# A change to a kernel

A Trainium2 kernel in raw Bass. Each change is traced through the code before it is run; then its result is given, and at the end why.

## The inputs

From the reference program:

~~~python
D_MODEL = 1024
BATCH = 1
SEQ = 512
DEPTH = 2
N_META = 16
H_A = 4
QK_NOPE = 128
QK_ROPE = 64
V_DIM = 128
Q_LORA = 256
KV_LORA = 128
ROPE_THETA = 10000.0
Q_BLOCK = 128
H_B = 8
N_B = 64
RW = H_B * N_B
DECAY_LORA = 64
AAA_LORA = 64
GATE_LORA = 128
VRES_LORA = 32
RWKV_GN_EPS = 64e-5
MIX = H_A * V_DIM + RW
MLA_COLS = Q_LORA + KV_LORA + QK_ROPE
RWKV_COLS = 3 * RW + 2 * DECAY_LORA + 2 * AAA_LORA + GATE_LORA
IN_COLS = MLA_COLS + RWKV_COLS
N_GROUPS = 4
EXPERTS_PER_GROUP = 8
N_EXPERTS = N_GROUPS * EXPERTS_PER_GROUP
TOP_K = 2
E_HID = 256
MOE_BLOCK = 128
DN_ALPHA = (2 * DEPTH) ** 0.25
DN_BETA = (8 * DEPTH) ** -0.25
LN_EPS = 1e-5
RMS_EPS = 1e-6
DEPTH_2 = 1
CTX_LEN = 256
GRID_W = 64
HEAD_DIM = 64
BRANCH_WIDTH = 512
N_BRANCH = 3
A_HEADS = 8
A_KV_HEADS = 2
WINDOW = 128
B_HEADS = 8
B_KV_HEADS = 2
C_HEADS = 4
C_DK = 128
C_DV = 128
CHUNK = 64
BLOCK = 128
D_FF = 2816
CONV_W = 3
AXIS_ROPE_DIM = HEAD_DIM // 2
N_MOD = 6
EPS = 1e-6
NEG_BIG = -1e30
def setup_inputs(seed=0):
    out = dict(first_inputs(seed))
    for name, value in second_inputs(seed + 1).items():
        if name != "x":
            out[name + "_2"] = value
    return out
def setup_inputs(seed=0):
    import zlib
    import numpy as np
    out = dict(_drawn_inputs(seed))
    spreads = {}
    factors = {'mla_q_norm': 7.266,
     'mla_kv_norm': 4.391,
     'mla_out_norm': 6.364,
     'rwkv_w2': 3.988,
     'rwkv_k_k': 8.0,
     'rwkv_k_a': 4.52,
     'rwkv_gn_g': 8.0,
     'rwkv_gn_b': 8.0,
     'rwkv_v0': 2.859,
     'moe_b_group': 8.0,
     'moe_b_expert': 8.0,
     'ctx_2': 4.554,
     'b_mod_2': 2.849,
     'norm_mix_2': 7.13,
     'norm_ffn_2': 9.616,
     'sink_a_2': 8.0,
     'qn_b_2': 8.0,
     'kn_b_2': 8.0,
     'gn_c_2': 8.0,
     'b_dw_2': 22.762}
    for name, (base, spread) in spreads.items():
        noise = np.random.default_rng([zlib.crc32(name.encode()), seed]).standard_normal(out[name].shape)
        drawn = base * np.exp(spread * noise) if base else spread * noise
        out[name] = jnp.asarray(drawn.astype(out[name].dtype))
    for name, factor in factors.items():
        out[name] = (out[name] * factor).astype(out[name].dtype)
    return out
~~~

## The kernel

This version passes the check below. Parts that the changes do not touch are left out, as marked.

~~~python
from contextlib import ExitStack
import numpy as np
import concourse.bass as bass
from concourse import mybir
P = 128
D = 1024
KD = D // P
SEQ, META = 512, 16
T = SEQ + META
TC = 88
NC1 = T // TC
HT = T // 2
# ... lines 13 to 15 left out
H_B, N_B = 8, 64
RW = H_B * N_B
RT = RW // P
# ... lines 19 to 37 left out
WC = 48
# ... lines 39 to 44 left out
LT, CT = SEQ // P, CTX // P
# ... lines 46 to 73 left out
class Chain:
    def __init__(self, eng, sem):
        self.eng, self.sem, self.n = eng, sem, 0
    def mark(self, ins):
        ins.then_inc(self.sem, 1)
        self.n += 1
    def __call__(self, ins):
        self.mark(ins)
        self.eng.wait_ge(self.sem, self.n)
    def sync(self):
        self.eng.wait_ge(self.sem, self.n)
class Kernel:
    def __init__(self, nc):
        self.nc = nc
# ... lines 88 to 103 stand in the diff
        self.i = k.stages
        k.stages += 1
        self.sems = [k.pool_sems[n] if n in k.pool_sems else
                     self.stack.enter_context(k.nc.semaphore(f"{n}_{self.i}")) for n in self.names]
        self.block = k.nc.Block()
# ... lines 109 to 119 stand in the diff
                        sp.sem_clear(s)
                @clear.scalar
                def _(act):
                    for s in sems[1::4]:
                        act.sem_clear(s)
                @clear.vector
                def _(dve):
                    for s in sems[2::4]:
                        dve.sem_clear(s)
                @clear.tensor
                def _(pe):
                    for s in sems[3::4]:
                        pe.sem_clear(s)
                if pool:
                    @clear.gpsimd
                    def _(gp):
                        for s in pool:
                            gp.dma_reset(range(s.num, s.num + 1))
                            gp.sem_clear(s)
        self.stack.__exit__(*exc)
def split2(ap):
    return ap.rearrange("p (a b) -> p a b", a=2)
def linear(k, name, strips, evac, on="vector", before=()):
    nc, ps = k.nc, k.ps
    tiles = [(s, key, outs) for s, (_, ts) in enumerate(strips) for key, outs in ts]
# ... lines 145 to 150 left out
        def _(sp):
            for s, (ld, _) in enumerate(strips):
                if s >= 2 and ld:
                    sp.wait_ge(product, upto[s - 2])
                for dst, src in ld:
                    sp.dma_start(dst, src).then_inc(landed[s % 2], 16)
# ... lines 157 to 187 left out
    for _ in range(n):
        pe.matmul(k.ps[:, 7, 0:512], lhsT=k.ident, rhs=k.h[:, 0, 0:512], start=True, stop=True)
def halves(pairs, rows=P):
# ... lines 191 to 194 left out
    nc, ps, cst = k.nc, k.ps, k.cst
# ... lines 196 to 236 left out
def prelude(k, a):
    nc, ps = k.nc, k.ps
    RING, WIDE = 6, 2048
# ... lines 240 to 249 left out
    with ExitStack() as tmp:
        def sb(name, shape, dt=F32):
            return k.sb(name, shape, dt, stack=tmp)
        rows = sb("rows", [TC, NC1, D])
# ... lines 254 to 259 left out
        c = sb("c_silu", [P, KD, 2])
        flat = sb("m_rows", [P, STRIPS, 512])
        ring = [sb(f"wmod{i}", [P, WIDE]) for i in range(RING)]
        mods_of = lambda s: 6 + s % 2
# ... lines 264 to 270 stand in the diff
            x_in, wmod_in = landed[0:NC1], landed[NC1:]
            @block.sync
            def _(sp):
                sp.dma_start(k.par2[:, :], a["par2"]).then_inc(par_in, 16)
                sp.dma_start(k.cst[:, :], a["k_cst"]).then_inc(par_in, 16)
                sp.dma_start(rows[0:META, 0, :], a["meta_tokens"]).then_inc(x_in[0], 16)
                sp.dma_start(rows[META:TC, 0, :], a["x"][0, 0:TC - META, :]).then_inc(x_in[0], 16)
# ... lines 278 to 280 left out
                sp.dma_start(k.ident, a["k_ident"]).then_inc(consts_in, 16)
                def stream(n):
# ... lines 283 to 285 left out
                    sp.dma_start(ring[n % RING][:, :], w[:, i, s * WIDE:(s + 1) * WIDE]
                                 ).then_inc(wmod_in[n % RING], 16)
                for n in range(RING):
                    stream(n)
                sp.dma_start(pos[:, META:T], a["positions"].to_broadcast([P, SEQ])).then_inc(pos_in, 16)
# ... lines 291 to 295 left out
                for half in (0, N_B):
                    at = slice(half, half + WC)
# ... lines 298 to 309 left out
            def _(gp):
                gp.iota(pos[:, 0:META], pattern=[[1, META]], base=-META, channel_multiplier=0).then_inc(pos_set, 1)
                gp.memset(k.level[:, :, :, :], 0).then_inc(blanked, 1)
                gp.memset(k.tri2[:, :, :, :], 0.0).then_inc(blanked, 1)
                gp.memset(k.eye2[:, :], 0.0).then_inc(blanked, 1)
                gp.memset(k.reset[:, :], 1.0).then_inc(blanked, 1)
                gp.wait_ge(blanked, 4)
                gp.memset(k.reset[:, 0:T].rearrange("p (c n) -> p c n", n=WC)[:, :, 0:1], 0.0)
                gp.memset(k.reset[:, T:T + 1], 0.0)
            @block.tensor
            def _(pe):
# ... lines 321 to 330 left out
                def turn_strip(s):
# ... lines 332 to 334 left out
                    for q in range(4):
                        for m in range(4):
                            at = 2 * (4 * s + m)
# ... lines 338 to 397 left out
            def _(dve):
# ... lines 399 to 425 left out
                b0 = COL2["b_mod"]
# ... lines 427 to 443 left out
    nc, ps = k.nc, k.ps
# ... lines 445 to 450 left out
        def _(dve):
            for q, (n, i, t) in enumerate(flat):
                dve.tensor_tensor(scratch[:, q, 0:cols], t, t, ALU.mult).then_inc(squared, 1)
            for n in range(len(parts)):
                dve.wait_ge(root, n + 1)
                dve.reciprocal(stat[:, n, 0:cols], stat[:, n, 0:cols]).then_inc(steps, 1)
# ... lines 457 to 471 left out
        def _(act):
            for n in range(len(parts)):
                act.wait_ge(summed, n + 1)
                act.activation(split2(stat[:, n, 0:cols]),
                               ps[:, 2 * (n % 4):2 * (n % 4) + 2, 0:half], ACT.Sqrt,
                               bias=k.eps(eps), scale=1.0 / width).then_inc(root, 1)
def rope(k, name, tiles, rot, cos, sin, tmp):
    nc, ps = k.nc, k.ps
# ... lines 480 to 483 left out
        def _(pe):
            for n, t in enumerate(tiles):
                if n >= 4:
                    pe.wait_ge(done, n - 3)
                for h in range(2):
                    last = pe.matmul(ps[:, 2 * (n % 4) + h, 0:half], lhsT=rot,
                                     rhs=t[:, h * half:(h + 1) * half], start=True, stop=True)
                last.then_inc(partner, 1)
        @block.vector
        def _(dve):
            chain = Chain(dve, steps)
            for n, t in enumerate(tiles):
                dve.wait_ge(partner, n + 1)
                chain(dve.tensor_tensor(split2(tmp[:, 0:cols]),
                                        ps[:, 2 * (n % 4):2 * (n % 4) + 2, 0:half], split2(sin),
                                        ALU.mult))
                chain(dve.tensor_tensor(t, t, cos, ALU.mult))
                dve.tensor_tensor(t, t, tmp[:, 0:cols], ALU.add).then_inc(done, 1)
                dve.wait_ge(done, n + 1)
def mix_in(k, a, li):
    nc, ps = k.nc, k.ps
# ... lines 505 to 508 left out
    with ExitStack() as tmp:
        def sb(name, shape):
            return k.sb(name, shape, stack=tmp)
# ... lines 512 to 533 left out
        with k.stage("par_in", "uq_in", "win_mla", "win_rest", "win_odd", "win_even", "rest_in", "lat_made", "lat_kept", "squared",
# ... lines 535 to 688 left out
            def _(act):
# ... lines 690 to 711 left out
                def keep(u):
                    x, at = u // 3, slice(u % 3 * TC, (u % 3 + 1) * TC)
# ... lines 714 to 800 left out
    nc, ps = k.nc, k.ps
    E, LOW = 64, 32
    with ExitStack() as tmp:
        def sb(name, shape):
            return k.sb(name, shape, stack=tmp)
# ... lines 806 to 974 left out
def rwkv(k, a, li):
    nc, ps = k.nc, k.ps
    r, key, v = (k.u[:, n * RT:(n + 1) * RT, :] for n in range(3))
    decay_in, rate_in, gate_in = (k.u[:, 3 * RT + n, :] for n in range(3))
    with ExitStack() as tmp:
        kk = k.sb("kk", [P, RT, T], stack=tmp)
        sig = [k.sb(f"sig{d}", [P, RT, T], stack=tmp) for d in range(2)]
        rate = [k.sb(f"rate{d}", [P, RT, T], stack=tmp) for d in range(2)]
# ... lines 983 to 988 left out
        k.early_in = [k.right.enter_context(nc.semaphore(f"early_in{n}")) for n in range(PRE)]
        mix_close(k, a, li, r, key, v, rate, sig, kk, y, gate_in)
def wkv(k, a, r, key, v, kk, sig, rate, y):
    nc, ps = k.nc, k.ps
    R = WC + N_B
    LAST = WLEVELS - 1
    CHAINS, STEPS, GAP, RING = 2 * WN, 16, 4, 4
    with ExitStack() as tmp:
        def sb(name, shape, dt=F32):
            return k.sb(name, shape, dt, stack=tmp)
        one_less = sb("one_less", [P, RT])
        state = [sb(f"state{d}", [P, RT, N_B]) for d in range(2)]
# ... lines 1001 to 1011 stand in the diff
        by = [[sb(f"by{b}{z}", [R, RT, 2, WC]) for z in range(RING)] for b in range(2)]
        inv = [sb(f"inv{z}", [P, 2, RT, WC]) for z in range(RING)]
        nt = [sb(f"nt{z}", [R, RT, WC]) for z in range(RING)]
        def chunk(c):
            i, d = c // 2, c % 2
            return WN - 1 - i if d else i
        def cut(t, c):
            return t[:, :, chunk(c) * WC:(chunk(c) + 1) * WC]
# ... lines 1020 to 1024 left out
        ROWS_OF = [slice(0, N_B), slice(N_B, P)]
        OWN = [slice(0, WC), slice(N_B, R)]
        OTHER = [slice(N_B, R), slice(0, WC)]
        def heads():
            for f in range(RT):
                for b in range(2):
                    yield f, b, ROWS_OF[b], OWN[b]
        def bank_a(c):
# ... lines 1033 to 1048 stand in the diff
                             a["k_zeros"][None, :, :].to_broadcast([ROWS // P, P, D])).then_inc(y_cleared, 16)
                sp.wait_ge(y_cleared, 16)
            @block.gpsimd
            def _(gp):
                chain = Chain(gp, pool)
# ... lines 1054 to 1096 stand in the diff
                    act.wait_ge(v_turned, n + 1)
                    act.activation(v_tok[:, 2 * n:2 * n + 2, :].rearrange("p c n -> p (c n)"),
                                   ps[0:R, n, :], ACT.Copy).then_inc(v_kept, 1)
                for c, p in woven():
# ... lines 1101 to 1107 stand in the diff
                        act.activation(e_pos[d][:, :, 1 - d:1 - d + WC], cut(sig[d], c), ACT.Exp,
                                       scale=-DECAY).then_inc(decays, 1)
                        if c >= RING:
                            act.wait_ge(state_kept, c - RING + 1)
                        end = 0 if d else WC - 1
                        act.activation(e_end[z][:, :, :], cut(sig[d], c)[:, :, end:end + 1], ACT.Exp,
                                       scale=-DECAY).then_inc(decays, 1)
                    elif p == 1:
                        for b, bank in enumerate((bank_b(c, 1), bank_a(c + 1))):
                            act.wait_ge(turned, 2 * c + b + 1)
                            act.activation(tok[z][:, b, :, :].rearrange("p f n -> p (f n)"),
                                           ps[0:R, bank, 0:RT * N_B], ACT.Copy).then_inc(tok_kept, 1)
                    elif 3 <= p < 13 and p % 2:
                        level = (p - 1) // 2
                        act.wait_ge(x_made[z], WLEVELS * n + level + 1)
                        act.activation(nt[z][:, :, :], ps[0:R, bank_a(c), 0:RT * WC].rearrange(
                            "p (f n) -> p f n", f=RT), ACT.Copy).then_inc(x_kept[z], 1)
                    elif p == 13:
                        act.wait_ge(right, c + 1)
                        act.activation(rn[d][:, :, :].rearrange("p f n -> p (f n)"),
                                       ps[0:R, bank_b(c, 0), 0:RT * N_B], ACT.Copy,
                                       scale=-1.0).then_inc(right_kept, 1)
# ... lines 1130 to 1136 stand in the diff
                for i in range(WN):
                    for f, b, hb, hw in heads():
                        last = pe.matmul(ps[OTHER[b], i // 2,
                                            (i % 2) * RW // 2 + f * N_B:(i % 2) * RW // 2 + (f + 1) * N_B],
                                         lhsT=v[hb, f, i * WC:(i + 1) * WC], rhs=k.ident[hb, hb],
                                         start=True, stop=True)
                    if i % 2 or i == WN - 1:
                        last.then_inc(v_turned, 1)
                pe.wait_ge(v_kept, (WN + 1) // 2)
                pe.wait_ge(cleared, 2)
                for c, p in woven():
                    z, d, n = c % RING, c % 2, c // RING
                    i = chunk(c)
                    a0, b0, b1 = bank_a(c), bank_b(c, 0), bank_b(c, 1)
                    if p == 1:
                        if c >= RING:
# ... lines 1153 to 1165 stand in the diff
                                last.then_inc(crossed, 1)
                        if c >= 3:
# ... lines 1168 to 1174 stand in the diff
                        pe.wait_ge(masked, 2 * c + 2)
                        for f, b, hb, hw in heads():
                            last = pe.matmul(ps[hw, a0, f * WC:(f + 1) * WC], lhsT=by[b][z][hw, f, 0, :],
                                             rhs=k.ident[hw, hw], start=True, stop=True)
                        last.then_inc(x_made[z], 1)
                    elif p < 13 and p % 2:
                        level = (p - 1) // 2
                        pe.wait_ge(grafted[z], WLEVELS * n + level)
# ... lines 1183 to 1185 left out
                        last.then_inc(x_made[z], 1)
                    elif 3 < p < 13:
                        level = (p - 2) // 2
                        pe.wait_ge(x_kept[z], LAST * n + level)
                        if level < LAST:
                            for f, b, hb, hw in heads():
                                pe.matmul(ps[hw, a0, f * WC:(f + 1) * WC], lhsT=inv[z][hw, 1, f, :],
                                          rhs=nt[z][hw, f, :], start=True, stop=True)
                        for f, b, hb, hw in heads():
                            last = pe.matmul(ps[hw, a0, (RT + f) * WC:(RT + f + 1) * WC], lhsT=nt[z][hw, f, :],
                                             rhs=inv[z][hw, 1, f, :], start=True, stop=True)
                        last.then_inc(y_made[z], 1)
                    elif p == 13:
                        pe.wait_ge(masked, 2 * min(c + 3, CHAINS))
# ... lines 1200 to 1212 stand in the diff
                        pe.wait_ge(right_kept, c + 1)
                        pe.wait_ge(grafted[z], WLEVELS * (n + 1))
                        for f, b, hb, hw in heads():
                            last = pe.matmul(ps[hw, b1, f * N_B:(f + 1) * N_B], lhsT=inv[z][hw, 1, f, :],
                                             rhs=rn[d][hw, f, :], start=True, stop=True)
# ... lines 1218 to 1232 stand in the diff
            def _(dve):
                chain = Chain(dve, steps)
                c0 = COL1["k_a"]
                dve.tensor_scalar(one_less[:, :], k.par1[:, c0:c0 + RT], -1.0, 1.0, ALU.mult,
                                  ALU.add).then_inc(cleared, 1)
                for d in range(2):
                    dve.memset(state[d][:, :, :], 0.0)
                    one = WC if d else 0
                    last = dve.memset(e_pos[d][:, :, one:one + 1], 1.0)
                last.then_inc(cleared, 1)
                dve.wait_ge(cleared, 2)
                for c, p in woven():
                    z, d, n = c % RING, c % 2, c // RING
                    a0, b0, b1 = bank_a(c), bank_b(c, 0), bank_b(c, 1)
                    if p == 0:
# ... lines 1248 to 1253 stand in the diff
                    elif p == 1:
                        for b, bank in enumerate((a0, b0)):
                            dve.wait_ge(crossed, 2 * c + b + 1)
                            dve.tensor_tensor(
                                by[b][z][:, :, :, :].rearrange("p f x n -> p f (x n)"),
                                ps[0:R, bank, 0:RT * 2 * WC].rearrange("p (f n) -> p f n", f=RT),
                                k.tri2[0:R, 2 * d + b, :, :].rearrange("p x n -> p (x n)")[:, None, :].to_broadcast(
                                    [R, RT, 2 * WC]), ALU.mult).then_inc(masked, 1)
                    elif p == 2:
# ... lines 1263 to 1269 left out
                        dve.wait_ge(x_made[z], WLEVELS * n + 1)
# ... lines 1271 to 1301 left out
def mix_close(k, a, li, r, key, v, rate, sig, kk, y, gate_in):
    nc, ps = k.nc, k.ps
    bonus, sq, s = sig[0], sig[1], kk
    with ExitStack() as tmp:
        def sb(name, shape):
            return k.sb(name, shape, stack=tmp)
# ... lines 1308 to 1321 left out
        def at(kind, n):
# ... lines 1323 to 1332 left out
            def _(sp):
                sp.dma_start(wt[:, 0:RT, 0:FIRST], w[:, 0:RT, 0:FIRST]).then_inc(att_w0, 16)
                sp.dma_start(wt[:, 0:RT, FIRST:D], w[:, 0:RT, FIRST:D]).then_inc(att_w1, 16)
                sp.dma_start(wt[:, RT:KD, :], w[:, RT:KD, :]).then_inc(y_w, 16)
                for n in range(SOON):
                    load_early(k, a, li, sp, n)
            @block.gpsimd
            def _(gp):
                gp.memset(sel[:, :, :], 0.0).then_inc(pool_steps, 1)
                gp.wait_ge(pool_steps, 1)
                for i in range(RT):
                    gp.tensor_copy(sel[:, i, 2 * i:2 * i + 2], k.ones_h[:, 0:P:N_B]).then_inc(sel_set, 1)
                for i in range(RT):
                    gp.tensor_copy(spread[:, i, :].rearrange("p (b n) -> p b n", b=2),
                                   k.ident[0:H_B, 2 * i:2 * i + 2, None].to_broadcast([H_B, 2, N_B])
                                   ).then_inc(spread_set, 1)
# ... lines 1349 to 1503 left out
    nc, ps = k.nc, k.ps
    with ExitStack() as tmp:
        def sb(name, shape, dt=F32):
            return k.sb(name, shape, dt, stack=tmp)
# ... lines 1508 to 1520 left out
def route(k, a, li, rt, gate, dest, slots, owner, turns_left):
    nc, ps = k.nc, k.ps
    def sb(name, shape, dt=F32):
        return k.sb(name, shape, dt, stack=rt)
    tri, iota = k.before, k.iota
    rows = sb("h_rows_sb", [TC, NC1, D])
    lg = sb("logits", [TC, NC1, NR])
    big = 1000.0
    gp = sb("g_prob", [TC, NC1, GROUPS])
    ep = sb("e_prob", [TC, NC1, PER_GROUP])
    t8 = sb("t8", [TC, NC1, PER_GROUP])
    one = sb("one", [TC, 8, NC1, 1])
    ohg = sb("oh_group", [TC, NC1, GROUPS])
    oh = [sb(f"oh{n}", [TC, NC1, PER_GROUP]) for n in range(2)]
    both = [sb(f"assigned{n}", [TC, NC1, EXPERTS]) for n in range(2)]
# ... lines 1536 to 1554 left out
    with k.stage("logits_made", "h_turned", "h_kept", "h_stored", "g_shifted", "g_exp", "e_shifted", "e_exp",
# ... lines 1556 to 1558 left out
        def wide(x, n):
            return x.to_broadcast([TC, NC1, n])
        @block.sync
        def _(sp):
            load_early(k, a, li, sp, SOON)
            for j in range(NC1):
                sp.wait_ge(kept, j + 1)
                sp.dma_start(k.h_rows[j * TC:(j + 1) * TC, :], rows[:, j, :]).then_inc(stored, 16)
                if j == 2:
                    load_early(k, a, li, sp, SOON + 1)
            for n in range(SOON + 2, PRE):
                load_early(k, a, li, sp, n)
            sp.wait_ge(stored, 16 * NC1)
        @block.gpsimd
        def _(gpo):
            gpo.memset(slots[:, NBLK:NBLK + 1], 0).then_inc(tail_set, 1)
        @block.tensor
        def _(pe):
            for j in range(NC1):
                of = slice(N_B * (2 * j // NC1), N_B * (2 * j // NC1) + NR)
                at = j % (NC1 // 2) * TC
# ... lines 1580 to 1713 left out
def experts(k, a, li, ex, slots, owner, turns_left, early, early_in):
    nc, ps = k.nc, k.ps
    Z = range(2)
    def sb(name, shape, dt=F32):
        return k.sb(name, shape, dt, stack=ex)
# ... lines 1719 to 1742 left out
    with k.stage("blank_set", "passed_gp", "passed_pe", "passed_act", *[f"{n}{z}" for n in names for z in Z],
                 also=early_in) as (block, blank_set, passed_gp, passed_pe, passed_act, *sems):
# ... lines 1745 to 1943 left out
def combine(k, cb, gate, dest):
    nc, ps = k.nc, k.ps
# ... lines 1946 to 1951 left out
    with k.stage(*landed_names, "first_weighted", "weighted", "summed", "meant", "squared", "rooted", "inverted",
                 "normed", "c_turned", "act_kept", "dve_kept", also=[k.h_back]) as (block, *sems):
        landed = sems[0:NC1]
        first, weighted, summed, meant, squared, rooted, inverted, normed, turned, act_kept, dve_kept = sems[NC1:]
# ... lines 1956 to 1960 left out
        def _(gp):
            for j in range(NC1):
                for n in range(2):
                    gp.indirect_dma_start(
                        out=y[:, j, n, :], out_offset=None, in_=k.y_rows[:, :],
                        in_offset=bass.IndirectOffsetOnAxis(ap=dest[:, n, j:j + 1].bitcast(U32), axis=0)
                    ).then_inc(landed[j], 16)
        @block.tensor
        def _(pe):
            for j in range(NC1):
                pe.wait_ge(normed, j + 1)
                if j >= 4:
                    pe.wait_ge(act_kept, j - 3)
                    pe.wait_ge(dve_kept, j - 3)
                for f in range(KD):
                    last = pe.transpose(ps[:, 2 * (j % 4) + f // 4, (f % 4) * TC:(f % 4 + 1) * TC],
                                        row(j)[:, f * P:(f + 1) * P], k.ident[0:TC, 0:TC])
                last.then_inc(turned, 1)
# ... lines 1979 to 2047 left out
    nc, ps = k.nc, k.ps
    x = [k.h[:, f, META:T] for f in range(KD)]
    w_in = a["w_in_2"][0].rearrange("(t p) n -> p t n", p=P)
# ... lines 2051 to 2078 left out
    nc, ps = k.nc, k.ps
    rows = k.sb("ctx_rows", [P, CT, D], stack=t)
# ... lines 2081 to 2089 left out
        def _(sp):
            sp.dma_start(rows[:, :, :], a["ctx_2"][0].rearrange("(j p) n -> p j n", p=P)
                         ).then_inc(ctx_landed, 16)
            for z in range(2):
                sp.dma_start(ring[0][:, :, 256 * z:256 * (z + 1)], w_in[:, :, 768 + 256 * z:1024 + 256 * z]
                             ).then_inc(ring_in[z], 16)
            for n, c0 in ((1, 1280), (0, 512)):
                sp.dma_start(ring[1][:, :, n * P:(n + 1) * P], w_in[:, :, c0:c0 + P]).then_inc(ring_in[2], 16)
# ... lines 2098 to 2116 left out
        def _(gp):
            gp.wait_ge(ctx_kept, CT)
            for f in range(KD):
                gp.tensor_tensor(sq_c[:, f, :], hc[:, f, :], hc[:, f, :], ALU.mult).then_inc(squared_ctx, 1)
# ... lines 2121 to 2160 left out
def attend(k, a, at, w_in, hl, hc, ys, cq, lf, cv, ring, ring_in):
    nc, ps = k.nc, k.ps
    HD, W = 64, CTX + SEQ
    def sb(name, shape):
        return k.sb(name, shape, stack=at)
# ... lines 2166 to 2168 left out
    tiles = ([("q", 1, m, 1) for m in range(4)] + [("k", n, 0, c) for n in (1, 0) for c in range(2)]
             + [("q", 0, m, 1) for m in range(4)] + [("v", 0, j, 1) for j in range(ST)])
# ... lines 2171 to 2201 left out
            def _(sp):
                sp.dma_start(table[:, :, :], a["k_axial"]).then_inc(table_in, 16)
                sp.wait_ge(made, 4)
                sp.dma_start(ring[0][:, :, :], w_in[:, :, 0:512]).then_inc(qa_in, 16)
                sp.wait_ge(made, QA)
                sp.dma_start(ring[1][:, :, 0:128], w_in[:, :, 640:768]).then_inc(v_in, 16)
                sp.dma_start(ring[1][:, :, 128:256], w_in[:, :, 1408:1536]).then_inc(v_in, 16)
# ... lines 2209 to 2308 left out
def branch_attention(k, a, at, w_in, hl, hc, q, kt, v, ys, cq, lf, cv, gate_w, gate_w_in):
    nc, ps = k.nc, k.ps
    HD, W = 64, CTX + SEQ
    scale = float(HD) ** -0.5
    def sb(name, shape):
        return k.sb(name, shape, stack=at)
# ... lines 2315 to 2337 left out
    def pieces(tiles):
        half, at_, out = len(tiles) * P // 2, 0, []
        for t in tiles:
            lo, hi = at_, at_ + P
            for bank in range(2):
                s, e = max(lo, bank * half), min(hi, (bank + 1) * half)
                if s < e:
                    key = t * P + s - lo
# ... lines 2346 to 2357 left out
    with k.stage("tables_in", "wc_even", "wc_odd", "scored", "peaked", "weighed", "sunk", "normed", "turned",
# ... lines 2359 to 2487 left out
        def _(dve):
# ... lines 2489 to 2525 left out
            def empty(t):
                _, kind, c, m = fills[t]
                dve.wait_ge(filled, t + 1)
                if kind == "q":
                    dst, src = cq[:, 2 * c + m, :], ps[:, 7, :]
                else:
                    dst, src = dest[kind][:, m, 256 * c:256 * (c + 1)], ps[:, 7, 0:256]
                dve.tensor_copy(dst, src).then_inc(emptied, 1)
            def store(b):
                n, blk = pairs[4 * b][0:2]
                dve.wait_ge(summed, b + 1)
                for g in range(2):
                    for e in range(2):
                        src = ps[HD * g:HD * (g + 1), 6, :].rearrange("p (f b q) -> p b f q", b=2, q=P)[:, e, :, :]
# ... lines 2540 to 2567 left out
def gated_scan(k, a, t, w_in, hl, q, lf, v, yc, cg, gate_w, gate_w_in):
    nc, ps = k.nc, k.ps
    D2, H, AHEAD = range(2), 4, 3
    ROUNDS = CT + LT
    def sb(name, shape):
        return k.sb(name, shape, stack=t)
    spans = [sb(f"spans{d}", [P, 8, P]) for d in D2]
    after = [sb(f"after{d}", [P, P]) for d in D2]
    level = [sb(f"level{d}", [P, 8, P]) for d in D2]
    state = [sb(f"c_state{d}", [P, H, P]) for d in D2]
# ... lines 2578 to 2612 left out
    with k.stage("spans_in", "bound_in", "wcg_in0", "wcg_in1", "gate_made", "gate_kept", "q_ready", "prepared",
# ... lines 2614 to 2680 left out
        def _(pe):
# ... lines 2682 to 2734 left out
            def pair(i):
# ... lines 2736 to 2741 left out
                at = lat(s, d)
# ... lines 2743 to 2780 left out
        def _(act):
# ... lines 2782 to 2788 left out
                act.activation(soft_of(r, d), soft_of(r, d), ACT.Ln, bias=k.eps("one")).then_inc(soft_log, 1)
                act.wait_ge(lifted, 2 * r + d + 1)
                act.activation(lift_of(r, d), lift_of(r, d), ACT.Ln, bias=k.eps("one")).then_inc(lift_log, 1)
            def rate(r, d):
# ... lines 2793 to 2848 left out
        def _(dve):
# ... lines 2850 to 2899 left out
            for i in range(N + 2):
                if i < N:
                    s, d, h = units[i]
                    at = lat(s, d)
# ... lines 2904 to 2936 left out
                if i >= 2:
                    s, d, h = units[i - 2]
                    at = lat(s, d)
# ... lines 2940 to 2948 left out
class Quarters:
    def __init__(self, x, extra, n):
        v = x.rearrange("p (i e) n -> p i e n", e=2)
        h = x.shape[2] // 2
        self.n = n
        self.b11, self.b12 = v[:, :, 0, 0:h], v[:, :, 0, h:2 * h]
        self.b21, self.b22 = v[:, :, 1, 0:h], v[:, :, 1, h:2 * h]
        self.t1 = self.b12
        self.t2, self.t3, self.t4 = [t.rearrange("p (i n) -> p i n", i=n) for t in extra]
class Corners:
    def __init__(self, w, c0, sums):
        v = w.rearrange("p (i e) n -> p i e n", e=2)
        n = v.shape[1]
        self.n = n
        self.a11, self.a12 = v[:, :, 0, c0:c0 + P], v[:, :, 1, c0:c0 + P]
        self.a21, self.a22 = v[:, :, 0, c0 + P:c0 + 2 * P], v[:, :, 1, c0 + P:c0 + 2 * P]
        self.s3 = self.a21
        self.s1, self.s2, self.s4 = [sums[:, q, 0:n * P].rearrange("p (i n) -> p i n", i=n) for q in range(3)]
def close(k, a, tl, w_in, hl, hc, ys, mod, gain, x):
    nc, ps = k.nc, k.ps
    RING, STRIP, H = 5, 256, SEQ // 2
    HALF = FT // 2
    def sb(name, shape):
        return k.sb(name, shape, stack=tl)
    ring = [sb(f"wt{z}", [P, KD * STRIP]) for z in range(RING)]
    sums = [sb(f"w_sums{z}", [P, 3, 4 * P]) for z in range(2)]
    acc = sb("merged", [P, KD, SEQ])
    up = sb("ff_up", [P, FT, SEQ])
    side = [sb(f"ff_side{z}", [P, SEQ]) for z in range(2)]
# ... lines 2978 to 2982 left out
    sq, root, sq_end, rows = up, up[:, 4:8, :], acc, acc
# ... lines 2984 to 2993 left out
    loads, item, users, strips, at = [], {}, [], [], {}
# ... lines 2995 to 2999 left out
        at[kind, n, s] = len(strips)
# ... lines 3001 to 3024 left out
    def weights(name):
        z, src = item[name] % RING, loads[item[name]]
# ... lines 3027 to 3040 left out
    posts = []
    for kind, n, s, *_ in strips:
        posts.append((posts[-1] if posts else 0) + (kind in ("up", "out") or (kind == "ff" and n == 0)))
    with k.stage("p6_made", "p7_made", "p3_made", "made", "p1_kept", "split", "t_made", "u2_made", "u34_made",
# ... lines 3045 to 3051 stand in the diff
            f_scaled, turned, kept, stored, steps, *w_landed):
        t_order = [("gate", 0), ("y", 0), ("y", 1), ("y", 2)] + [("acc", s) for s in range(4)] + [("ff", z)
                                                                                              for z in range(2)]
        t_count = {name: 4 * (n + 1) for n, name in enumerate(t_order)}
        t_for = {at["gate", 0, 0]: ("gate", 0), **{at["up", n, 0]: ("y", n) for n in range(3)},
                 OUT: ("acc", 3), FF: ("ff", 1)}
        @block.sync
        def _(sp):
# ... lines 3060 to 3065 left out
            for j in range(LT):
                sp.wait_ge(kept, j + 1)
                sp.dma_start(a["out"][0, j * P:(j + 1) * P, :],
                             rows[:, 2 * j:2 * j + 2, :].rearrange("p a n -> p (a n)")).then_inc(stored, 16)
# ... lines 3070 to 3231 left out
        def _(gp):
            for m in range(1, KD - 2):
                gp.wait_ge(x_squared, m + 1)
                if m > 1:
                    gp.wait_ge(x_folded, m - 1)
                gp.tensor_tensor(st[:, 1, :], sq[:, 0, :] if m == 1 else st[:, 1, :], sq[:, m, :],
                                 ALU.add).then_inc(x_folded, 1)
# ... lines 3239 to 3381 left out
        k.ps = k.top.enter_context(nc.psum_tensor("ps", [P, 8, 512], F32))
        k.cst = k.sb("cst", [P, 8])
        k.ident = k.sb("ident", [P, P])
# ... lines 3385 to 3402 left out
        k.ones_d, k.ones_h, k.ident = k.ones_d[:, :], k.ones_h[:, :], k.ident[:, :]
# ... lines 3404 to 3418 left out
        k.before = k.sb("before", [TC, TC], stack=s1)
# ... lines 3420 to 3468 left out
        same = t[:, None] // (2 * s) == t[None, :] // (2 * s)
# ... lines 3470 to 3505 left out
    after = (s > m).astype(np.float32)
# ... lines 3507 to 3524 left out
    two = lambda v: np.concatenate([v, v], axis=-1)
# ... lines 3526 to 3547 left out
~~~

## The check

Each version is built for the chip and then run in the instruction-level simulator with its race detector on. The run must end, and the outputs must be finite and agree with the reference within bounds. A version can fail by a data race, a semaphore race, a deadlock, NaN or inf, wrong values, a read of memory that it has not written, or a refusal by the build. The simulator fills memory that was never written with NaN and refuses most reads of bytes that still belong to an earlier tile.

## Change 1, to the kernel above

~~~diff
--- before.py
+++ after.py
@@ -88,16 +88,17 @@
         self.top = ExitStack()
         self.stages = 0
         self.pool_sems = {}
+        self.spent = None
     def sb(self, name, shape, dt=F32, stack=None, side="left"):
         return (stack or self.top).enter_context(self.nc.sbuf_tensor(name, shape, dt, side=side))
-    def stage(self, *names, also=()):
-        return Stage(self, names, also)
+    def stage(self, *names, also=(), settle=False):
+        return Stage(self, names, also, settle)
     def pool_dma_sems(self, *names):
         for n in names:
             self.pool_sems[n] = self.top.enter_context(self.nc.semaphore(n))
 class Stage:
-    def __init__(self, k, names, also=()):
-        self.k, self.names, self.also = k, names, list(also)
+    def __init__(self, k, names, also=(), settle=False):
+        self.k, self.names, self.also, self.settle = k, names, list(also), settle
     def __enter__(self):
         k = self.k
         self.stack = ExitStack()
@@ -109,11 +110,23 @@
         self.b = self.block.__enter__()
         return (self.b, *self.sems)
     def __exit__(self, *exc):
+        k = self.k
+        pool = [s for n, s in zip(self.names, self.sems) if n in k.pool_sems]
+        sems = [s for n, s in zip(self.names, self.sems) if n not in k.pool_sems] + self.also
+        spent, k.spent = k.spent, None
+        if exc[0] is None and spent is not None:
+            @self.b.sync
+            def _(sp):
+                for s in spent[0]:
+                    sp.sem_clear(s)
         self.block.__exit__(*exc)
+        if spent is not None:
+            spent[1].__exit__(None, None, None)
+        if exc[0] is None and not (pool or self.also or self.settle):
+            k.spent = (sems, self.stack)
+            return
         if exc[0] is None:
-            with self.k.nc.Block() as clear:
-                pool = [s for n, s in zip(self.names, self.sems) if n in self.k.pool_sems]
-                sems = [s for n, s in zip(self.names, self.sems) if n not in self.k.pool_sems] + self.also
+            with k.nc.Block() as clear:
                 @clear.sync
                 def _(sp):
                     for s in sems[0::4]:
@@ -264,7 +277,7 @@
         with k.stage("blanked", "consts_in", "par_in", "pos_in", "pos_set", "grid_in", "c_done", "ps_clear", "centred", "emb_squared",
                      "emb_root", "emb_ready", "emb_turned", "emb_copied", "ang_ready", "streamed", "strip_kept",
                      "strip_turned", "modded", "gained", "pre_chain", *[f"x_in{j}_" for j in range(NC1)],
-                     *[f"wmod_in{i}" for i in range(RING)]) as (
+                     *[f"wmod_in{i}" for i in range(RING)], settle=True) as (
                 block, blanked, consts_in, par_in, pos_in, pos_set, grid_in, c_done, ps_clear, centred, emb_squared, emb_root,
                 emb_ready, emb_turned, emb_copied, ang_ready, streamed, strip_kept, strip_turned, modded, gained,
                 steps, *landed):
@@ -1001,11 +1014,10 @@
         v_tok = sb("v_tok", [R, WN + 1, RW // 2])
         e_pos = [sb(f"e_pos{d}", [P, RT, WC + 1]) for d in range(2)]
         e_neg = [sb(f"e_neg{d}", [P, RT, WC]) for d in range(2)]
-        bet = [sb(f"bet{d}", [P, RT, WC]) for d in range(2)]
         kh = [sb(f"kh{d}", [P, RT, WC]) for d in range(2)]
-        side = [sb(f"side{d}", [P, RT, R]) for d in range(2)]
+        side = [sb(f"side{d}", [P, RT, 2 * N_B]) for d in range(2)]
         rn = [sb(f"rn{d}", [R, RT, N_B]) for d in range(2)]
-        uv = [sb(f"uv{d}", [R, 2, RT, N_B]) for d in range(2)]
+        uv = [sb(f"uv{z}", [R, 2, RT, N_B]) for z in range(RING)]
         e_end = [sb(f"e_end{z}", [P, RT, 1]) for z in range(RING)]
         kaprho = [sb(f"kaprho{z}", [P, RT, 2, WC]) for z in range(RING)]
         tok = [sb(f"tok{z}", [R, 2, RT, N_B]) for z in range(RING)]
@@ -1033,16 +1045,16 @@
             return c % 4
         def bank_b(c, n):
             return 4 + 2 * (c % 2) + n
-        with k.stage("y_cleared", "cleared", "uv_blank", "v_turned", "v_kept", "uv_set", "decays", "staged", "paired",
+        with k.stage("y_cleared", "cleared", "side_blank", "v_turned", "v_kept", "uv_set", "keyed", "decays", "staged", "paired",
                      "turned", "tok_kept", "crossed", "masked", "inv_set", "right", "right_kept",
                      "solved", "u_kept", "grown", "out_made", "state_kept", "y_kept", "pool_chain",
                      "state_chain", *[f"{n}{z}" for n in ("x_made", "x_kept", "y_made", "grafted")
                                       for z in range(RING)]) as (block, *sems):
             y_cleared, *sems = sems
-            (cleared, uv_blank, v_turned, v_kept, uv_set, decays, staged, paired, turned, tok_kept, crossed,
+            (cleared, side_blank, v_turned, v_kept, uv_set, keyed, decays, staged, paired, turned, tok_kept, crossed,
              masked, inv_set, right, right_kept, solved, u_kept, grown, out_made, state_kept, y_kept,
-             pool, steps) = sems[0:23]
-            x_made, x_kept, y_made, grafted = [sems[23 + RING * n:23 + RING * (n + 1)] for n in range(4)]
+             pool, steps) = sems[0:24]
+            x_made, x_kept, y_made, grafted = [sems[24 + RING * n:24 + RING * (n + 1)] for n in range(4)]
             @block.sync
             def _(sp):
                 sp.dma_start(k.y_rows.rearrange("(a p) n -> a p n", p=P),
@@ -1054,43 +1066,37 @@
                 c0 = COL1["k_a"]
                 ka = k.par1[:, c0:c0 + RT, None].to_broadcast([P, RT, WC])
                 for d in range(2):
-                    gp.memset(side[d][:, :, :], 0.0).then_inc(uv_blank, 1)
-                    gp.wait_ge(uv_blank, 2 * d + 1)
-                    gp.memset(uv[d][:, :, :, :], 0.0).then_inc(uv_blank, 1)
-                    gp.wait_ge(uv_blank, 2 * d + 2)
+                    gp.memset(side[d][:, :, :], 0.0).then_inc(side_blank, 1)
+                    gp.wait_ge(side_blank, d + 1)
                 gp.wait_ge(cleared, 1)
                 for c, p in woven():
                     z, d = c % RING, c % 2
                     if p == 0:
-                        chain.mark(gp.tensor_tensor(bet[d][:, :, :], cut(kk, c), cut(rate[d], c), ALU.mult))
+                        if c >= 2:
+                            gp.wait_ge(turned, 2 * (c - 1))
                         chain(gp.tensor_tensor(kh[d][:, :, :], cut(rate[d], c), ka, ALU.mult))
                         chain(gp.tensor_tensor(kh[d][:, :, :], kh[d][:, :, :],
                                                one_less[:, :, None].to_broadcast([P, RT, WC]), ALU.add))
-                        chain(gp.tensor_tensor(kh[d][:, :, :], kh[d][:, :, :], cut(key, c), ALU.mult))
-                        gp.wait_ge(decays, 3 * c + 1)
-                        if c >= 2:
-                            gp.wait_ge(turned, 2 * (c - 1))
                         for b in range(2):
                             rows = ROWS_OF[b]
-                            for src, at in ((bet, OWN[b]), (kh, OTHER[b])):
-                                gp.tensor_tensor(side[d][rows, :, at], src[d][rows, :, :], e_neg[d][rows, :, :],
-                                                 ALU.mult).then_inc(staged, 1)
-                                gp.wait_ge(staged, 4 * c + 2 * b + 1 + (src is kh))
+                            gp.tensor_tensor(side[d][rows, :, OWN[b]], cut(kk, c)[rows], cut(rate[d], c)[rows],
+                                             ALU.mult).then_inc(keyed, 1)
+                            gp.wait_ge(keyed, 4 * c + 2 * b + 1)
+                            gp.tensor_tensor(side[d][rows, :, OTHER[b]], kh[d][rows, :, :], cut(key, c)[rows],
+                                             ALU.mult).then_inc(keyed, 1)
+                            gp.wait_ge(keyed, 4 * c + 2 * b + 2)
                         if c >= RING:
                             gp.wait_ge(solved, c - RING + 1)
                         gp.tensor_copy(inv[z][:, :, :, :].rearrange("p x f n -> p (x f) n"),
                                        k.eye2[:, None, :].to_broadcast([P, 2 * RT, WC])).then_inc(inv_set, 1)
                         gp.wait_ge(inv_set, c + 1)
-                    elif p == 8:
-                        if c >= 2:
-                            gp.wait_ge(out_made, c - 1)
+                        if c >= RING:
+                            gp.wait_ge(out_made, c - RING + 1)
                         gp.wait_ge(v_kept, (WN + 1) // 2)
                         for b in range(2):
-                            gp.memset(uv[d][OWN[b], b, :, :], 0.0).then_inc(uv_set, 1)
-                            gp.wait_ge(uv_set, 4 * c + 2 * b + 1)
-                            gp.tensor_copy(uv[d][OTHER[b], b, :, :], v_tok[OTHER[b], chunk(c), :].rearrange(
+                            gp.tensor_copy(uv[z][OTHER[b], b, :, :], v_tok[OTHER[b], chunk(c), :].rearrange(
                                 "p (f n) -> p f n", f=RT)).then_inc(uv_set, 1)
-                            gp.wait_ge(uv_set, 4 * c + 2 * b + 2)
+                            gp.wait_ge(uv_set, 2 * c + b + 1)
             @block.scalar
             def _(act):
                 for n in range((WN + 1) // 2):
@@ -1101,7 +1107,7 @@
                     z, d, n = c % RING, c % 2, c // RING
                     if p == 0:
                         if c >= 2:
-                            act.wait_ge(staged, 4 * (c - 1))
+                            act.wait_ge(staged, c - 1)
                             act.wait_ge(paired, c - 1)
                         act.activation(e_neg[d][:, :, :], cut(sig[d], c), ACT.Exp,
                                        scale=DECAY).then_inc(decays, 1)
@@ -1130,7 +1136,7 @@
                     elif p == 14:
                         act.wait_ge(solved, c + 1)
                         for b in range(2):
-                            act.activation(uv[d][OWN[b], b, :, :].rearrange("p f n -> p (f n)"),
+                            act.activation(uv[z][OWN[b], b, :, :].rearrange("p f n -> p (f n)"),
                                            ps[OWN[b], bank_b(c, 1), 0:RT * N_B], ACT.Copy).then_inc(u_kept, 1)
             @block.tensor
             def _(pe):
@@ -1153,13 +1159,13 @@
                             pe.wait_ge(y_kept, c - RING + 1)
                             pe.wait_ge(state_kept, c - RING + 1)
                             pe.wait_ge(grafted[z], WLEVELS * n)
-                        pe.wait_ge(staged, 4 * c + 4)
+                        pe.wait_ge(staged, c + 1)
                         pe.wait_ge(paired, c + 1)
                         if c >= 1:
                             pe.wait_ge(tok_kept, 2 * c)
                         for f, b, hb, hw in heads():
                             last = pe.matmul(ps[0:R, (a0, b0)[b], f * 2 * WC:(f + 1) * 2 * WC],
-                                             lhsT=side[d][hb, f, :],
+                                             lhsT=side[d][hb, f, 0:R],
                                              rhs=kaprho[z][hb, f, :, :].rearrange("p x n -> p (x n)"),
                                              start=True, stop=True)
                             if f == RT - 1:
@@ -1168,7 +1174,7 @@
                             pe.wait_ge(grafted[(c - 3) % RING], WLEVELS * ((c - 3) // RING + 1))
                         for f, b, hb, hw in heads():
                             last = pe.transpose(ps[0:R, (b1, bank_a(c + 1))[b], f * N_B:(f + 1) * N_B],
-                                                side[d][hb, f, :], k.ident[hb, hb])
+                                                side[d][hb, f, 0:R], k.ident[hb, hb])
                             if f == RT - 1:
                                 last.then_inc(turned, 1)
                     elif p == 2:
@@ -1200,13 +1206,14 @@
                         if c >= 2:
                             pe.wait_ge(state_kept, c - 1)
                             pe.wait_ge(y_kept, c - 1)
-                        pe.wait_ge(uv_set, 4 * c + 4)
-                        for f, b, hb, hw in heads():
-                            pe.matmul(ps[hw, b0, f * N_B:(f + 1) * N_B], lhsT=kaprho[z][hb, f, 0, :],
-                                      rhs=state[d][hb, f, :], start=(f == 0), stop=False)
-                        for f, b, hb, hw in heads():
-                            last = pe.matmul(ps[hw, b0, f * N_B:(f + 1) * N_B], lhsT=by[b][z][:, f, 0, :],
-                                             rhs=uv[d][:, b, f, :], start=False, stop=(f == RT - 1))
+                        for f in range(RT):
+                            o = slice(f * N_B, (f + 1) * N_B)
+                            for b in range(2):
+                                pe.matmul(ps[OWN[b], b0, o], lhsT=kaprho[z][ROWS_OF[b], f, 0, :],
+                                          rhs=state[d][ROWS_OF[b], f, :], start=True, stop=False)
+                            for b in range(2):
+                                last = pe.matmul(ps[OWN[b], b0, o], lhsT=by[b][z][OTHER[b], f, 0, :],
+                                                 rhs=v_tok[OTHER[b], i, o], start=False, stop=True)
                         last.then_inc(right, 1)
                     elif p == 14:
                         pe.wait_ge(tok_kept, 2 * min(c + 3, CHAINS))
@@ -1218,15 +1225,16 @@
                         last.then_inc(solved, 1)
                     elif p == 15:
                         pe.wait_ge(u_kept, 2 * c + 2)
+                        pe.wait_ge(uv_set, 2 * c + 2)
                         for f, b, hb, hw in heads():
                             pe.matmul(ps[hb, b1, f * WC:(f + 1) * WC], lhsT=state[d][hb, f, :],
                                       rhs=kaprho[z][hb, f, 1, :], start=(f == 0), stop=False)
                         for f, b, hb, hw in heads():
                             last = pe.matmul(ps[hb, b0, f * N_B:(f + 1) * N_B], lhsT=tok[z][:, b, f, :],
-                                             rhs=uv[d][:, b, f, :], start=True, stop=True)
+                                             rhs=uv[z][:, b, f, :], start=True, stop=True)
                         last.then_inc(grown, 1)
                         for f, b, hb, hw in heads():
-                            last = pe.matmul(ps[hb, b1, f * WC:(f + 1) * WC], lhsT=uv[d][:, b, f, :],
+                            last = pe.matmul(ps[hb, b1, f * WC:(f + 1) * WC], lhsT=uv[z][:, b, f, :],
                                              rhs=by[b][z][:, f, 1, :], start=False, stop=(f == RT - 1))
                         last.then_inc(out_made, 1)
             @block.vector
@@ -1248,6 +1256,10 @@
                         dve.wait_ge(decays, 3 * c + 3)
                         if c >= RING:
                             dve.wait_ge(out_made, c - RING + 1)
+                        dve.wait_ge(keyed, 4 * c + 4)
+                        wide = side[d][:, :, :].rearrange("p f (x n) -> p f x n", x=2)[:, :, :, 0:WC]
+                        dve.tensor_tensor(wide, wide, e_neg[d][:, :, None, :].to_broadcast([P, RT, 2, WC]),
+                                          ALU.mult).then_inc(staged, 1)
                         dve.tensor_tensor(kaprho[z][:, :, 0, :], cut(kk, c), e_pos[d][:, :, d:d + WC], ALU.mult)
                         dve.tensor_tensor(kaprho[z][:, :, 1, :], cut(r, c), e_pos[d][:, :, 1 - d:1 - d + WC],
                                           ALU.mult).then_inc(paired, 1)
@@ -3045,7 +3057,8 @@
                  "assembled", "posted", "gate_kept", "centre_kept", "down_emptied",
                  "c_gated", "c_squared", "c_summed", "c_root", "c_ready", "x_squared", "x_folded", "x_summed", "x_root",
                  "x_scaled", "hl_made", "side_made", "silu_done", "gated", "f_squared", "f_summed", "f_root",
-                 "f_scaled", "o_turned", "o_kept", "o_stored", "dve_chain", *[f"w_in{z}" for z in range(RING)]) as (
+                 "f_scaled", "o_turned", "o_kept", "o_stored", "dve_chain", *[f"w_in{z}" for z in range(RING)],
+                 settle=True) as (
             block, p6_made, p7_made, p3_made, made, p1_kept, split, t_made, u2_made, u34_made, assembled, posted,
             gate_kept, centre_kept, down_emptied, c_gated, c_squared, c_summed, c_root, c_ready,
             x_squared, x_folded, x_summed, x_root, x_scaled, hl_made, side_made, silu_done, gated, f_squared, f_summed, f_root,
~~~

### Trace

1. The diff, hunk by hunk.
 - `Kernel`/`Stage`: adds `spent` and `settle`. On exit, a stage with no pool semaphore, no `also` and no `settle` keeps its semaphores. The next stage's sync queue clears them.
 - Prelude stage: `settle=True`.
 - `wkv` tensors: `bet` goes, `side` becomes [P, RT, 128], and `uv` goes from 2 to RING = 4 slots.
 - `wkv` semaphores: `uv_blank` becomes `side_blank` and `keyed` is added. The list has 24 names, with 16 more behind.
 - Pool: blanks `side` only, builds the unscaled products into `side`, and fills only the v half of `uv[z]` at p == 0.
 - Scalar: the `staged` wait is rescaled, and u is written to `uv[z]`.
 - Tensor: `staged` is rescaled, `side` is read through `0:R`, p == 13 is rewritten with `v_tok` operands, and p == 15 waits on `uv_set` and reads `uv[z]`.
 - Vector: multiplies `side` by `e_neg` in place and signals `staged`.
 - Closing stage: `settle=True`.

2. Deferred clears. Can a semaphore be reused while it still holds a value? `k.spent = (sems, self.stack)` leaves the stack open. The next stage's `__enter__` takes other semaphores, and `spent[1].__exit__` runs only after that stage's block has closed. The clears go out in that later block, where no engine waits on the old semaphores. A stage with `also` or pool semaphores still clears its own set in the `clear` block. The semaphores of two adjacent stages live together: `wkv` has 24 + 16 = 40 plus one neighbour, against the 256 that the Trainium skill's overview page gives. Nothing fails in the printed lines.

3. Semaphore unpacking in `wkv`. The name list after `y_cleared` runs cleared, side_blank, v_turned, v_kept, uv_set, keyed, decays, staged, paired, turned, tok_kept, crossed (12), then masked through y_kept (10), then two chains: 24. The slices `sems[0:24]` and `24 + RING * n` agree with it.

4. `side` on the Pool and Vector queues. WC = 48, N_B = 64, R = 112, so OWN is 0:48 and 64:112. The view `rearrange(... x=2)[:, :, :, 0:WC]` covers columns 0:48 and 64:112, exactly the product columns. Columns 48:64 keep the blank zero.
 For c = 0, Pool reaches `keyed` 1, 2, 3, 4 and Vector waits for 4*0+4 = 4. For c = 1 the values are 5 to 8, with a wait of 8. For c = 2, Pool first waits `turned` >= 2, so the transposes of c = 0 have read `side[0]`, and the cross products were issued before them on the in-order matmul stream. `kh[0]` is rewritten after each earlier read was waited through `keyed`. At the last c the same formulas hold.

5. `e_neg` and `staged`. Scalar waits `staged` >= c-1 before rewriting `e_neg[d]`. At c = 2 that is 1, the Vector multiply of c = 0. The multiply waits `decays` 3c+3, which includes the `e_neg` increment. PE waits `staged` >= c+1. The counts close.

6. Could the new Pool wait on `out_made` close a cycle? At c = 4 Pool waits for `out_made` 1, given by PE at p == 15 of c = 0. The `keyed` increments of c = 4 come before that wait, and Vector already holds the same wait at p == 0. PE's p == 15 for c = 0 needs `uv_set` 2, given by Pool at c = 0. No cycle is visible, though the order of `woven()` is left out.

7. p == 13 accumulation. For each f, b = 0 and b = 1 both start with `start=True` on quadrants 0-1 and 2-3 of bank b0, then each gets its second matmul. The next f clears has_written bits over the bank, as the PSUM page of the Trainium skill describes, but the groups of the earlier f are finished, so their data stays. The columns accumulate correctly.
 The operands agree: `by[b][z][OTHER[b], f, 0, :]` and `v_tok[OTHER[b], i, o]` both start at partition 64 for b = 0 and 0 for b = 1, with K = 48. `v_tok` is complete through PE's `v_kept` wait, so dropping the old `uv_set` wait here is covered.

8. Row tiles at p == 13. For b = 0 the first matmul reads rows 0:64 and the second rows 64:112, and both write partitions 0:48 of bank b0. The PSUM page says that two TensorE writes from different row tiles into one bank and quadrant can collide. The b = 1 start matmul, on rows 64:128, stands between them and shares a row tile with the b = 0 addition. The Trainium skill does not say that this separation is enough. It stays a possible fault.

9. `uv[z]`: who writes each row before p == 15? Pool writes `uv[z][OTHER[b], b, :, :]`, rows 64:112 for b = 0 and 0:48 for b = 1. Scalar at p == 14 writes `uv[z][OWN[b], b, :, :]`, rows 0:48 for b = 0 and 64:112 for b = 1. Their union for either b is 0:48 and 64:112. What fills rows 48:64? The old lines did: `gp.memset(uv[d][:, :, :, :], 0.0)`. The hunk removes that memset, and its replacement blanks only `side[d]`. The OWN memset that also went never touched 48:64. No remaining printed line writes those 16 rows in any of the four slots.

10. Are these rows read? At p == 15, `rhs=uv[z][:, b, f, :]` takes all R = 112 partitions, against `lhsT=tok[z][:, b, f, :]`. The next loop uses `lhsT=uv[z][:, b, f, :]` against `by[b][z][:, f, 1, :]`. So c = 0, z = 0 contracts over partitions 48 to 63. The `tok` rows there are zero, transposed from the blank columns of `side`, but zero times NaN is still NaN, and a leftover of another tensor is refused at the read. `uv` is allocated inside `wkv`'s own stack, on the left side where earlier stages opened and closed large temporaries, so its bytes may carry an earlier tensor's tag.

11. Could an earlier step of c = 0 fail the same way? `rn` reads `ps[0:R, b0, ...]`, whose rows 48:64 were written by the cross products over `0:R`. p == 14 contracts only `hw` rows, and p == 13 no longer uses `uv`. The first bad read is therefore p == 15 of c = 0, on every schedule.

12. Weighing. The row-tile meeting at p == 13 is only possible. The missing blank of rows 48:64 is certain and is met in the first chunk. The forecast is a read of bytes of `uv` that nothing wrote under that name. If the bytes were instead wholly untouched, the same fault would surface.

Verdict before the run: it reads memory that it has not written, or goes out of bounds (chance of passing: 4 in 100).

### Result

The version failed with a data race.

~~~text
PsumBankConflict: PSUM bank conflict (core 0): PE WRITE(ps) and the earlier PE WRITE(ps) both use PSUM bank 4, partitions 0-31, and nothing orders them: the earlier instruction is PE instruction #1283 and engine PE is only synchronized with PE instructions through #1242. PSUM collision: two Tensor Engine matmuls from different row tiles (stationary operands at SBUF partitions 0 and 64, tiling mode 64x64) write the same PSUM bank quadrant (partitions 0-47 and 0-47) without ordering. The PE array runs different row tiles of one tiling mode concurrently; on trn2 this is NRT error 1004 (PSUM_COLLISION) at 4 or more fp32 columns per matmul and silently wrong sums at 1-2 columns.
Prior Instruction I-3960 :  PE Matmult wait:S[masked_3]>=6 out=[dt.float32@ps_set+2048:[[4096, 48], [1, 64]]] in=[dt.float32@state0_set:[[256, 64], [1, 64]], dt.float32@kaprho0_set:[[384, 64], [1, 48]]] start_tensor_calc=True stop_tensor_calc=False tile_size=(64, 64) tile_position=(0, 0) 
Current Instruction I-3962 :  PE Matmult out=[dt.float32@ps_set+2048:[[4096, 48], [1, 64]]] in=[dt.float32@v_tok_set+196608:[[3072, 48], [1, 64]], dt.float32@by00_set+24576:[[384, 48], [1, 48]]] start_tensor_calc=False stop_tensor_calc=True tile_size=(64, 64) tile_position=(64, 0) 
~~~

## Trying a fix

Step 8 named this pair: I-3960 reads `kaprho0` from partition 0 and I-3962 reads `by00` from 64, both into bank 4, partitions 0-47. PE needs a counted completion between them. Steps 9 and 10 show a second fault: rows 48:64 of `uv` need their blank again.

~~~diff
--- before.py
+++ after.py
@@ -1047,5 +1047,5 @@
             return 4 + 2 * (c % 2) + n
         with k.stage("y_cleared", "cleared", "side_blank", "v_turned", "v_kept", "uv_set", "keyed", "decays", "staged", "paired",
-                     "turned", "tok_kept", "crossed", "masked", "inv_set", "right", "right_kept",
+                     "turned", "tok_kept", "crossed", "masked", "inv_set", "seeded", "right", "right_kept",
                      "solved", "u_kept", "grown", "out_made", "state_kept", "y_kept", "pool_chain",
                      "state_chain", *[f"{n}{z}" for n in ("x_made", "x_kept", "y_made", "grafted")
@@ -1053,7 +1053,7 @@
             y_cleared, *sems = sems
             (cleared, side_blank, v_turned, v_kept, uv_set, keyed, decays, staged, paired, turned, tok_kept, crossed,
-             masked, inv_set, right, right_kept, solved, u_kept, grown, out_made, state_kept, y_kept,
-             pool, steps) = sems[0:24]
-            x_made, x_kept, y_made, grafted = [sems[24 + RING * n:24 + RING * (n + 1)] for n in range(4)]
+             masked, inv_set, seeded, right, right_kept, solved, u_kept, grown, out_made, state_kept, y_kept,
+             pool, steps) = sems[0:25]
+            x_made, x_kept, y_made, grafted = [sems[25 + RING * n:25 + RING * (n + 1)] for n in range(4)]
             @block.sync
             def _(sp):
@@ -1069,4 +1069,7 @@
                     gp.memset(side[d][:, :, :], 0.0).then_inc(side_blank, 1)
                     gp.wait_ge(side_blank, d + 1)
+                for z in range(RING):
+                    gp.memset(uv[z][:, :, :, :], 0.0).then_inc(side_blank, 1)
+                gp.wait_ge(side_blank, 2 + RING)
                 gp.wait_ge(cleared, 1)
                 for c, p in woven():
@@ -1207,12 +1210,13 @@
                             pe.wait_ge(state_kept, c - 1)
                             pe.wait_ge(y_kept, c - 1)
-                        for f in range(RT):
+                        for f, b, hb, hw in heads():
+                            last = pe.matmul(ps[hw, b0, f * N_B:(f + 1) * N_B], lhsT=kaprho[z][hb, f, 0, :],
+                                             rhs=state[d][hb, f, :], start=(f == 0), stop=False)
+                        last.then_inc(seeded, 1)
+                        pe.wait_ge(seeded, c + 1)
+                        for f, b, hb, hw in heads():
                             o = slice(f * N_B, (f + 1) * N_B)
-                            for b in range(2):
-                                pe.matmul(ps[OWN[b], b0, o], lhsT=kaprho[z][ROWS_OF[b], f, 0, :],
-                                          rhs=state[d][ROWS_OF[b], f, :], start=True, stop=False)
-                            for b in range(2):
-                                last = pe.matmul(ps[OWN[b], b0, o], lhsT=by[b][z][OTHER[b], f, 0, :],
-                                                 rhs=v_tok[OTHER[b], i, o], start=False, stop=True)
+                            last = pe.matmul(ps[hw, b0, o], lhsT=by[b][z][OTHER[b], f, 0, :],
+                                             rhs=v_tok[OTHER[b], i, o], start=False, stop=(f == RT - 1))
                         last.then_inc(right, 1)
                     elif p == 14:
~~~

All state products of a chunk finish before the first `v_tok` product starts, and within each pass the two row tiles write different quadrants. `start=(f == 0)` keeps every column's bit for the second pass. `seeded` makes 25 names before the four rings, 41 in all. The blanks end before Pool first raises `keyed`, hence before any write or read of `uv`. The remaining risk is another fault hidden behind the first, in left-out lines or the deferred clears. Chance of passing: 85 in 100.

The patched version passed the check.

The run confirms that waiting on `seeded` between the two passes removes the collision; the patched version was not run on a chip. This cures the fault and keeps the `v_tok` operands. It gives up alternating the two products for each `f` and adds one PE wait per chunk. The blank of `uv` was not tested alone. The forecast's "41 in all" leaves out `y_cleared`: the stage now has 42 semaphores.

## Why change 1 failed

The PSUM page decides the case: different row tiles may not write one bank and quadrant at once, and software must order them. `start` and `stop` order nothing. Before the change the addition took all 112 rows of `by[b][z][:, f, 0, :]`, more than a 64-row tile holds, which is likely what protected it.

A chip can meet this collision: the page measured error 1004 at 4 or more fp32 columns per matmul, and these write 64. This kernel on a chip was not run.

The trace in hindsight. Step 8 found the exact pair, then left it at "It stays a possible fault" because the b = 1 start matmul stands between. The PSUM page asks for synchronization between row tiles, and no wait is printed between the two loops. That matmul is no wait, so the conflict was certain under the rule. Step 12 called the row-tile meeting "only possible" and ranked p == 15 first, although p == 13 of the same chunk comes earlier.

Steps 9 and 10 name a second fault that the printed code supports: nothing fills rows 48:64 of `uv[z]`, and p == 15 reads all 112. No run showed it: the check stopped before it in the failing version, and the patched version adds a memset of every `uv[z]`.

Step 7 checked the clearing of bits and found it sound, but that says nothing about concurrent row tiles.

Step 2 miscounts the semaphores of `wkv`: the 24 names of step 3 leave out `y_cleared`, so the stage of the failing version has 25 + 16 = 41, not 40. This changes nothing in the outcome.

To carry over. When a change alters the SBUF partitions that matmuls read, or the PSUM bank and quadrant that they write, compare the row tiles of all matmuls that write one bank and quadrant, accumulated or not. If two fall in different row tiles of one tiling mode, look for a semaphore wait or an explicit drain that covers the completion of the earlier one before the later one starts, since an intervening matmul or an accumulation flag is neither.
